# A change to a kernel

A Trainium2 kernel in raw Bass. Each change is traced through the code before it is run; then its result is given, and at the end why.

## The inputs

From the reference program:

~~~python
D_MODEL = 1024
BATCH = 1
SEQ = 256
DEPTH = 2
D_MIX = D_MODEL
HEAD_DIM = 64
A_HEADS = 6
A_DIM = A_HEADS * HEAD_DIM
IDX_HEADS = 4
IDX_DIM = 64
TOPK_MAX = 256
Q_BLOCK = 128
B_HEADS = 6
B_DK = 64
B_DV = 64
B_DIM = B_HEADS * B_DV
HGRN_CHUNK = 64
C_GROUPS = 4
C_DIM = D_MIX - A_DIM - B_DIM
C_GROUP_DIM = C_DIM // C_GROUPS
C_CHUNK = 128
ROPE_THETA = 10000.0
F_DENSE = 2816
N_EXPERTS = 8
TOP_K = 2
F_EXPERT = 3584
N_DENSE = (DEPTH + 1) // 2
N_MOE = DEPTH // 2
EPS = 1e-6
IN_WIDTHS = (A_DIM, HEAD_DIM, HEAD_DIM, IDX_HEADS * IDX_DIM, IDX_DIM, IDX_HEADS, B_HEADS * B_DK, B_HEADS * B_DK, B_HEADS * B_DV, B_HEADS * B_DV, 2 * C_DIM)
IN_DIM = sum(IN_WIDTHS)
NSA_HEADS = 6
NSA_KV_GROUPS = 2
NSA_REP = NSA_HEADS // NSA_KV_GROUPS
N_BRANCH = 3
CMP_LEN = 32
CMP_STRIDE = 16
CMP_HIDDEN = 2 * HEAD_DIM
SEL_BLOCK = 64
SEL_TOP_N = 16
WINDOW = 512
NSA_Q_BLOCK = 32
MLA_HEADS = 5
MLA_Q_RANK = 256
MLA_KV_RANK = 128
MLA_NOPE_DIM = 64
MLA_ROPE_DIM = 32
MLA_V_DIM = 64
def setup_inputs(seed=0):
    out = dict(first_inputs(seed))
    for name, value in second_inputs(seed + 1).items():
        if name != "x":
            out[name + "_2"] = value
    return out
def setup_inputs(seed=0):
    import zlib
    import numpy as np
    out = dict(_drawn_inputs(seed))
    spreads = {}
    factors = {'hgrn_out_norm': 5.238,
     'gmlp_vnorm_g': 7.005,
     'gmlp_vnorm_b': 5.12,
     'gmlp_b_s': 7.888,
     'ln1_gain_2': 2.981,
     'cmp_pos_k_2': 8.0,
     'cmp_pos_v_2': 11.847,
     'mla_q_norm_2': 8.0,
     'mla_kv_norm_2': 8.0,
     'ret_gn_gain_2': 6.437,
     'ln2_gain_2': 4.414}
    for name, (base, spread) in spreads.items():
        noise = np.random.default_rng([zlib.crc32(name.encode()), seed]).standard_normal(out[name].shape)
        drawn = base * np.exp(spread * noise) if base else spread * noise
        out[name] = __import__('jax').numpy.asarray(drawn.astype(out[name].dtype))
    for name, factor in factors.items():
        out[name] = (out[name] * factor).astype(out[name].dtype)
    return out
~~~

## The kernel

This version passes the check below. Parts that the changes do not touch are left out, as marked.

~~~python
from contextlib import ExitStack
import numpy as np
import concourse.bass as bass
from concourse import mybir
F32 = mybir.dt.float32
I32 = mybir.dt.int32
ALU = mybir.AluOpType
ACT = mybir.ActivationFunctionType
AX = mybir.AxisListType.X
P = 128
S = 256
D = 1024
KD = D // P
DEPTH = 2
HD = 64
# ... lines 16 to 21 left out
C = 16
NB = S // C
NCMP = 15
CONST = {}
def constants():
    parts = []
# ... lines 28 to 30 left out
    def add(name, a):
        a = np.asarray(a, np.float32)
        a = a.reshape(a.shape[0], -1)
        if a.shape[0] < P:
            a = np.concatenate([a, np.zeros((P - a.shape[0], a.shape[1]), np.float32)])
        CONST[name] = (sum(x.shape[1] for x in parts), a.shape[1])
        parts.append(a)
# ... lines 38 to 54 left out
    def rates(theta, dim, heads, at, width=P):
# ... lines 56 to 71 left out
    for h in range(5):
        g = np.log(1.0 - 2.0 ** (-5.0 - h))
        j = np.arange(P)[:, None]
        i = np.arange(S)[None, :]
        decay[:, h, :S] = np.where(i >= j, np.exp(np.maximum(i - j, 0) * g), 0.0)
# ... lines 77 to 82 stand in the diff
CONSTS = constants()
DECAY = CONST.pop("decay")
VEC, VEC_LOADS = {}, []
def vector_rows():
    at = [0, 0, 0]
    for tile, name, rows in ((0, "c", 8), (0, "g_norm_mix", 16), (0, "g_norm_ffn", 16), (0, "g_final", 8),
                             (0, "ln1_gain_2", 16), (0, "ln2_gain_2", 16), (0, "final_gain_2", 8),
                             (0, "mla_q_norm_2", 4), (0, "mla_kv_norm_2", 2), (0, "hgrn_lb_logits", 6),
                             (1, "b_ada", 96), (2, "cmp_pos_k_2", 32), (2, "cmp_pos_v_2", 32)):
# ... lines 92 to 94 left out
    for name, rows in (("onorm", 2), ("ret_gain", 6)):
# ... lines 96 to 108 left out
def stream_items():
    before = [("ada", 0, i) for i in range(4)]
    experts, after = [], []
# ... lines 112 to 123 stand in the diff
                out += [("gate", g), ("up", g)]
# ... lines 125 to 135 left out
    for layer in range(DEPTH):
# ... lines 137 to 155 left out
    def up(self, engine, *name):
        self.last[engine] = self.last.get(engine, 0) + 1
        if name:
            assert (engine, *name) not in self.names, name
            self.names[(engine, *name)] = self.last[engine]
        return 1
    def at(self, engine, *name):
        if self.known is None:
            return 1
        return self.known[(engine, *name)]
    def now(self, engine):
        return self.last[engine]
def program(nc, given, out, known, stop=None, dumps=None):
    count = Counts(known)
    up, at, now = count.up, count.at, count.now
    with ExitStack() as ctx:
        def sb(name, shape, dt=F32):
            return ctx.enter_context(nc.sbuf_tensor(name, shape, dt))
        def sem(name):
            return ctx.enter_context(nc.semaphore(name))
        ring = sb("ring", [P, SLOTS, SLOT])
        const = sb("const", list(CONSTS.shape))
        vec_rows = sb("vec_rows", [P, 3, P])
# ... lines 179 to 182 left out
        cond = sb("cond", [P, KD])
# ... lines 184 to 188 left out
        SCR = sb("scratch", [P, 13200])
        acc = ctx.enter_context(nc.psum_tensor("acc", [P, 4, 512], F32))
        wrk = ctx.enter_context(nc.psum_tensor("wrk", [P, 4, 512], F32))
        def K(name):
            o, n = CONST[name]
            return const[:, o:o + n]
# ... lines 195 to 209 left out
        params_landed = sem("params_landed")
        landed = [sem(f"landed{i}") for i in range(SLOTS)]
        freed_by_pe = sem("freed_by_pe")
        freed_by_dve = sem("freed_by_dve")
        pe_done, act_done = sem("pe_done"), sem("act_done")
        dve_done, pool_done = sem("dve_done"), sem("pool_done")
# ... lines 216 to 239 left out
                counts["up"] += ffn_groups(width)[item[-1]][1] // P
# ... lines 241 to 342 left out
        pos = SCR[:, 6800:6800 + 2 * S].bitcast(I32).rearrange("p (b t) -> p b t", b=2)
# ... lines 344 to 349 left out
        REST = slice(2 * P, CONSTS.shape[1])
        x_landed, c_landed, rest_landed = sem("x_landed"), sem("c_landed"), sem("rest_landed")
        vec_loads = [(vec_rows[r:r + rows, t, :], flat_rows(g[name])) for name, t, r, rows in VEC_LOADS if name != "c"]
# ... lines 353 to 361 left out
        block = ctx.enter_context(nc.Block())
        stops = {}
        def body_sync(sp):
# ... lines 365 to 374 left out
            if stop is None:
                sources = {"egate": g["moe_w_gate"], "eup": g["moe_w_up"], "edown": g["moe_w_down"]}
                groups = ffn_groups(F_EXPERT)
                with sp.Fori(0, NE) as e:
                    for i, item in enumerate(EXPERTS):
# ... lines 380 to 388 left out
                        src = sources[item[0]][0][e]
# ... lines 390 to 400 left out
        accv = acc[:, :, :].rearrange("p b (h t) -> p (b h) t", t=S)
        T0, T1 = slice(0, P), slice(P, S)
        ident, ones, headsum = K("ident"), K("ones"), K("headsum")
        rstd = mixT[:, 0, :]
        def settle(eng, name, s):
            eng.wait_ge(s, now(name))
        ang = carve(SCR, 7312, 4, S)
        turns = carve(SCR, 8336, 4, S)
        fpos = carve(SCR, 9360, 2, S)
# ... lines 410 to 431 stand in the diff
        def start_pe(pe):
# ... lines 433 to 435 left out
            for k in range(KD):
# ... lines 437 to 442 stand in the diff
            mm.then_inc(pe_done, up("pe", "vec"))
        def start_dve(dve):
            dve.memset(mixT[:, 7, :], 0.0).then_inc(dve_done, up("dve"))
            dve.memset(vec_rows[:, :, :], 0.0).then_inc(dve_done, up("dve", "rows cleared"))
# ... lines 447 to 453 stand in the diff
            dve.tensor_tensor(stat[:, 3:6], a0, stat[:, 0:3], ALU.subtract).then_inc(dve_done, up("dve"))
# ... lines 455 to 464 left out
# ... lines 465 to 470 stand in the diff
            for i, (b, rate) in enumerate(((0, "rate64"), (1, "rate64"), (1, "rate16"), (1, "rate32"))):
                dve.tensor_scalar(ang[:, i, :], fpos[:, b, :], K(rate), None, ALU.mult).then_inc(dve_done, up("dve"))
            settle(dve, "dve", dve_done)
            dve.tensor_scalar(turns, ang, float(1 / (2 * np.pi)), ROUND, ALU.mult, ALU.add).then_inc(dve_done, up("dve"))
# ... lines 475 to 486 left out
# ... lines 487 to 517 stand in the diff
            dve.wait_ge(pe_done, at("pe", "ada sum", last))
            a, b = 4 * first, 4 * last + 4
            dve.tensor_tensor(mods[:, 0, a:b], place, columns("b_ada", a, b - a), ALU.add).then_inc(dve_done, up("dve", "mods", 0, last))
# ... lines 521 to 547 left out
        def gain_dve(dve, l, j):
            sc, name = ((8, "g_norm_mix"), (32, "g_norm_ffn"))[j]
            settle(dve, "dve", dve_done)
            dve.scalar_tensor_tensor(gain[:, 2 * l + j, :], mods[:, l, sc:sc + 8], 1.0, columns(name, 8 * l, 8),
                                     ALU.add, ALU.mult).then_inc(dve_done, up("dve", "gain", l, j))
# ... lines 553 to 561 left out
        def norm_act(act, tag, x_ready, scale_of, shift_of, place=None, wait_scale=(), between=lambda: None):
# ... lines 563 to 593 left out
        def project_pe(pe, tag, plan, i, bank, bank_read):
            name, item, mode, cols, m, p0, places = plan[i]
# ... lines 596 to 599 left out
            for k in range(KD):
# ... lines 601 to 604 left out
                else:
                    t = T0 if mode == "t0" else T1
                    mm = pe.matmul(acc[:, bank, 0:m], hT[:, k, t], cols(k), start=(k == 0), stop=(k == KD - 1))
            if i + 1 == len(plan) or plan[i + 1][1] != item:
# ... lines 609 to 624 stand in the diff
                act.wait_ge(freed_by_pe, freeing(item))
            else:
                act.wait_ge(pe_done, at("pe", "proj", tag, name))
            n = S if mode == "f" else m
            lo, hi = (p0, p0 + m) if mode == "f" else (0, P)
            for j, (place, func, scale) in enumerate(places):
                act.activation(place, acc[lo:hi, bank, 0:n], func, scale=scale)\
                   .then_inc(act_done, up("act", "proj", tag, name) if j == len(places) - 1 else up("act"))
        rope_tmp = [SCR[:, 12176 + 256 * i:12176 + 256 * (i + 1)] for i in range(4)]
        def rope_tile_pe(pe, tag, entry, bank, bank_read, tile_ready):
            name, tile, turn, tab, p0, rows = entry
# ... lines 636 to 640 left out
        def rope_tile_dve(dve, tag, i, entry, bank, tile_ready):
            name, tile, turn, tab, p0, rows = entry
            a, b = rope_tmp[2 * (i % 2)][p0:p0 + rows], rope_tmp[2 * (i % 2) + 1][p0:p0 + rows]
            dve.wait_ge(*tile_ready)
            settle(dve, "dve", dve_done)
            dve.tensor_tensor(a, tile, table[p0:p0 + rows, tab, 0, :], ALU.mult).then_inc(dve_done, up("dve"))
            dve.wait_ge(pe_done, at("pe", "rope", tag, name))
            dve.tensor_tensor(b, acc[p0:p0 + rows, bank, 0:S], table[p0:p0 + rows, tab, 1, :], ALU.mult)\
               .then_inc(dve_done, up("dve"))
            settle(dve, "dve", dve_done)
            dve.tensor_tensor(tile, a, b, ALU.add).then_inc(dve_done, up("dve", "rope", tag, name))
# ... lines 652 to 698 left out
        Z = lambda o, *shape: carve(SCR, o, *shape)
        AT2 = 8448
        flat_h = hT[:, :, :].rearrange("p k t -> p (k t)")
# ... lines 702 to 768 left out
                    dve.tensor_tensor_reduce(out=a_score[tag[0]][u % 2][:, lo:hi], in0=wrk[:, u % 2, lo:hi], in1=b["mask"][:, lo:hi],
                                             scale=b["scale"], scalar=3 * NEG, op0=ALU.add, op1=ALU.max,
                                             accum_out=a_stat(u, 0)[:, t:t + 1]).then_inc(dve_done, up("dve"))
# ... lines 772 to 804 left out
            dve.tensor_copy(b["place"], acc[b["p0"]:b["p0"] + HD, head % 2, 0:S]).then_inc(dve_done, up("dve", "head out", tag, head))
# ... lines 806 to 827 left out
        b_q, b_kk, b_f, b_g = Z(0, 3, S), Z(768, 3, S), Z(1536, 3, S), Z(2304, 3, S)
        b_i, c_u, c_v = Z(3072, 2, 384), Z(3840, 2, S), Z(4352, 2, S)
        s_q, s_k, s_iq, s_ik = Z(4864, 3, S), Z(5632, 1, S), Z(5888, 2, S), Z(6400, 1, S)
# ... lines 831 to 833 left out
        def plan1(l):
            items = [("in1", l, i) for i in range(len(IN1))]
            w = [w_cols(items[i], b - a) for i, (a, b) in enumerate(IN1)]
            def cols(i, c, n):
                return lambda k: w[i][:, k, c:c + n]
# ... lines 839 to 846 stand in the diff
            plan += [(f"bf{j}", items[3], "f", cols(3, P * j, P), P, 0,
                      [(b_f[:, j, :], ACT.Sigmoid, 1.0), (b_kk[:, j, :], ACT.Sigmoid, -1.0)]) for j in range(3)]
            plan += [(f"bq{j}", items[2], "f", cols(2, P * j, P), P, 0, [(b_q[:, j, :], ACT.Copy, 1.0)]) for j in range(3)]
# ... lines 850 to 855 left out
            tiles = [("iq0", s_iq[:, 0, :]), ("iq1", s_iq[:, 1, :]), ("ik", s_ik[:, 0, :]), ("ak", s_k[:, 0, :])]
# ... lines 857 to 874 left out
        def index_dve(dve, l):
            for h in range(4):
                dve.wait_ge(act_done, at("act", "index", l, h))
                for t, (lo, hi) in enumerate(QT):
# ... lines 879 to 883 left out
# ... lines 884 to 889 stand in the diff
# ... lines 890 to 897 left out
            dve.tensor_tensor(s_mask, s_mask, K("causal"), ALU.add).then_inc(dve_done, up("dve", "mask", l))
        def branches1(l):
            out = []
            for h in range(6):
                p0, j = HD * (h % 2), h // 2
                out.append(dict(q=s_q[p0:p0 + HD, j, :], k=s_k[p0:p0 + HD, 0, :], v=lambda t: s_v[:, t, :], mask=s_mask,
# ... lines 904 to 910 stand in the diff
            return (s[:, 0:256], s[:, 256:512], s[:, 512:1024].rearrange("p (g s) -> p g s", g=4), s[0:1, 1024:1536],
                    s[:, 1536:2048].rearrange("p (g t) -> p g t", g=4))
        def gmlp_turn_pe(pe, l):
            g_row, b_row, ws, bs, wsT = gmlp_parts(l)
            pe.wait_ge(*landing(("gmlp", l)))
# ... lines 916 to 919 left out
        def gmlp_mix_pe(pe, l):
            g_row, b_row, ws, bs, wsT = gmlp_parts(l)
            pe.wait_ge(dve_done, at("dve", "wsT", l))
            pe.wait_ge(dve_done, at("dve", "cv", l))
            for j in range(2):
# ... lines 925 to 929 left out
                for p in range(2):
                    i, p0 = 2 * j + p, HD * p
                    mm = pe.matmul(acc[p0:p0 + HD, j, 0:S].rearrange("p (n t) -> p n t", n=2), ones[0:1, 0:HD],
                                   bs[:, i * P:(i + 1) * P].unsqueeze(1).broadcast_to([1, 2, P]), start=False, stop=True,
                                   skip_group_check=True)
# ... lines 935 to 949 left out
        def gmlp_norm_dve(dve, l):
            g_row, b_row, ws, bs, wsT = gmlp_parts(l)
# ... lines 952 to 956 left out
            dve.wait_ge(*landing(("gmlp", l)))
            settle(dve, "dve", dve_done)
# ... lines 959 to 964 stand in the diff
        def gmlp_out_dve(dve, l):
            for j in range(2):
                if j == 0:
                    dve.wait_ge(pe_done, at("pe", "mixed", l, 0))
                else:
                    dve.wait_ge(freed_by_pe, freeing(("gmlp", l)))
                dve.tensor_tensor(mixT[:, 6 + j, :], acc[:, j, 0:S], c_u[:, j, :], ALU.mult).then_inc(dve_done, up("dve", "c out", l, j))
        def grid(v):
            return v.rearrange("p a (b c) -> p (a b) c", c=C)
        NP3 = 3 * NB
        r_w = [b_kk, Z(6800, 3, S)]
# ... lines 976 to 986 stand in the diff
        def band_psum(j, half):
            n = C - j
            return wrk[:, 2 * (j % 2) + half, 0:24 * n]
        wrkv = wrk[:, :, :].rearrange("p b (h t) -> p (b h) t", t=S)
        def turn_values_pe(pe, l):
            pe.wait_ge(act_done, at("act", "proj", ("1", l), "bi1"))
# ... lines 993 to 1014 left out
        def kv_pe(pe, l, a):
            if a == 0:
# ... lines 1017 to 1042 stand in the diff
            pe.wait_ge(act_done, at("act", "o squares", l))
# ... lines 1044 to 1046 left out
        def turned_values_act(act, l):
            act.wait_ge(pe_done, at("pe", "v turned", l))
            act.activation(r_v, wrkv[:, 0:3, :], ACT.Copy).then_inc(act_done, up("act", "v", l))
# ... lines 1050 to 1084 left out
        def band_dve(dve, l, j):
# ... lines 1086 to 1097 left out
            if j:
                settle(dve, "dve", dve_done)
                dve.tensor_tensor(grid(r_o)[:, :, j:C], grid(r_o)[:, :, j:C], o, ALU.add)\
# ... lines 1101 to 1129 stand in the diff
            rt = r_t.rearrange("p a t -> p (a t)").rearrange("p (h n) -> p h n", h=2)
            dve.tensor_scalar(rt, wrk[:, 0:2, 0:384], 1.0 / HD, EPS, ALU.mult, ALU.add).then_inc(dve_done, up("dve", "o mean square", l))
        def head_norm_dve(dve, l):
            inverse_root_dve(dve, ("o root", l), r_t)
            settle(dve, "dve", dve_done)
            dve.tensor_tensor(r_o, r_o, r_t, ALU.mult).then_inc(dve_done, up("dve"))
# ... lines 1136 to 1226 left out
        def x_ready(l):
# ... lines 1228 to 1241 stand in the diff
                steps += names
            for j in range(C):
                steps += BESIDE_BANDS[l].get(j, ())
# ... lines 1245 to 1250 stand in the diff
                return act_done, at("act", "proj", ("1", l), "ak" if name == "ik" else name)
            if kind == "a":
                return act_done, at("act", "ada parts", int(name))
            if kind == "s":
                return dve_done, at("dve", "mods", 0, int(name))
            return dve_done, at("dve", "rope", ("1", l), name)
# ... lines 1257 to 1260 left out
        def plan1_place(l, name):
            plan = plan1(l)
            return plan, [entry[0] for entry in plan].index(name)
# ... lines 1264 to 1274 stand in the diff
                ada_vec_pe(pe, int(name), bank, bank_read)
            elif kind == "s":
                ada_sum_pe(pe, int(name), acc[:, bank, 0:4], bank_read)
            else:
                i, entry, ready = rope1_entry(l, name)
                rope_tile_pe(pe, ("1", l), entry, bank, bank_read, ready)
        def step1_act(act, l, step):
            n = number1(l, step)
# ... lines 1283 to 1301 stand in the diff
            tag = ("1", l)
# ... lines 1303 to 1311 stand in the diff
            for step in AFTER_INDEX:
                step1_pe(pe, l, step)
            def beside(u):
# ... lines 1315 to 1330 stand in the diff
                kv_pe(pe, l, a)
            items = out_items("out1", l)
# ... lines 1333 to 1342 left out
        def block1_act(act, l):
# ... lines 1344 to 1359 stand in the diff
            att_act(act, tag, branches1(l), beside)
            turned_values_act(act, l)
# ... lines 1362 to 1368 stand in the diff
            for a in range(3):
# ... lines 1370 to 1373 left out
                     None, [(dve_done, at("dve", "gain", l, 1))])
# ... lines 1375 to 1390 stand in the diff
                    gates_dve(dve, l)
            att_dve(dve, tag, branches1(l), beside)
            weigh_dve(dve, l, 0)
            for j in range(C):
                if j + 1 < C:
                    weigh_dve(dve, l, j + 1)
                if j == C - 2:
                    whole_decays_dve(dve, l)
# ... lines 1399 to 1415 stand in the diff
            head_norm_dve(dve, l)
            residual_dve(dve, ("mix", l), mod_col(l, 16), out_waits(tag, out_items("out1", l)))
# ... lines 1418 to 1467 left out
                dve.tensor_tensor(m_cmp[2 + t], m_cmp[2 + t], K("before").rearrange("p (a b) -> p a b", a=NE), ALU.mult)\
# ... lines 1469 to 1781 left out
            def cols(i, c, n):
                return lambda k: w[i][:, k, c:c + n]
# ... lines 1784 to 1897 left out
        STEPS = STEPS_FIRST + tuple(step for steps in BESIDE for step in steps)
# ... lines 1899 to 1986 left out
        UPPER = slice(HD, P)
# ... lines 1988 to 2181 left out
        def end_act(act):
            for t in range(2):
                act.wait_ge(pe_done, at("pe", "result", t))
                act.activation(y_tok[:, t, :], flat_acc[:, t * D:(t + 1) * D], ACT.Copy).then_inc(act_done, up("act", "result", t))
        @block.sync
        def _(sp):
            body_sync(sp)
            for t in range(2):
# ... lines 2190 to 2195 stand in the diff
            block1_act(act, 0)
            dense_act(act)
            block1_act(act, 1)
            route_act(act)
            experts_act(act)
            norm_act(act, ("between",), residual_of(("ffn", 1)), vec_cols("g_final", 0), None, xT)
            for l in range(DEPTH):
                block2_act(act, l)
            norm_act(act, ("end",), residual_of(("mlp", 1)), vec_cols("final_gain_2", 0), None)
            end_act(act)
        @block.tensor
        def _(pe):
            start_pe(pe)
            block1_pe(pe, 0)
            dense_pe(pe)
            block1_pe(pe, 1)
            route_pe(pe)
            experts_pe(pe)
            norm_pe(pe, ("between",))
            for l in range(DEPTH):
                block2_pe(pe, l)
            norm_pe(pe, ("end",))
            end_pe(pe)
        @block.vector
        def _(dve):
            start_dve(dve)
            block1_dve(dve, 0)
            dense_dve(dve)
            block1_dve(dve, 1)
            route_dve(dve)
            experts_dve(dve)
            experts_end_dve(dve)
            norm_dve(dve, ("between",))
            for l in range(DEPTH):
                block2_dve(dve, l)
            norm_dve(dve, ("end",))
# ... lines 2232 to 2249 left out
    _, count = written(None, arrays, _bacc)
    nc, _ = written(count.names, arrays, _bacc)
    r = _run(nc, [{f"in_{name}_dram": a for name, a in arrays.items()}], core_ids=[0])
    return r.results[0]["out_0_dram"]
~~~

## The check

Each version is built for the chip and then run in the instruction-level simulator with its race detector on. The run must end, and the outputs must be finite and agree with the reference within bounds. A version can fail by a data race, a semaphore race, a deadlock, NaN or inf, wrong values, a read of memory that it has not written, or a refusal by the build. The simulator fills memory that was never written with NaN and refuses most reads of bytes that still belong to an earlier tile.

## Change 1, to the kernel above

~~~diff
--- before.py
+++ after.py
@@ -77,6 +77,7 @@
         decay[:, h, S:] = decay[:, h, :P]
     CONST["decay"] = decay.reshape(P, -1).astype(np.float32)
     add("blocks", (np.arange(P)[:, None] // C) == np.arange(P // C)[None, :])
+    add("blocks4", ((np.arange(P)[:, None] // C) % 4) == np.arange(4)[None, :])
     add("slot_ids", np.broadcast_to(np.arange(S)[None, :], (P, S)))
     add("before", np.broadcast_to((np.arange(NE)[None, :] < np.arange(NE)[:, None]).reshape(1, -1), (P, NE * NE)))
     return np.concatenate(parts, 1).astype(np.float32)
@@ -112,12 +113,12 @@
     for layer in range(DEPTH):
         out = before
         for i in IN1_ORDER:
-            if layer == 0 and i == 5:
-                out += [("ada", 0, 4), ("ada", 0, 5), ("ada", 0, 6)]
+            if i == 5:
+                out += [("ada", 0, 4), ("ada", 0, 5)] * (layer == 0) + [("gmlp", layer)]
             out.append(("in1", layer, i))
         if layer == 0:
-            out += [("ada", 0, 7), ("ada", 0, 8), ("ada", 0, 9)]
-        out += [("gmlp", layer)] + [("out1", layer, h) for h in range(2)]
+            out += [("ada", 0, 6), ("ada", 0, 7), ("ada", 0, 8), ("ada", 0, 9)]
+        out += [("out1", layer, h) for h in range(2)]
         if layer == 0:
             groups = ffn_groups(F_DENSE)
             for g in range(len(groups)):
@@ -410,22 +411,25 @@
         TWO_PI_PARTS = (6.28125, 0.0019340515136718750, 2 * np.pi - 6.28125 - 0.0019340515136718750)
         ROUND = 12582912.0
         def start_act(act):
+            for b, name in enumerate(("positions", "positions_2")):
+                r = g[name]
+                act.dma_start(pos[:, b, :], bass.AP(tensor=r.tensor, offset=r.offset, ap=[[0, P], [1, S]])).then_inc(rest_landed, 16)
+            act.dma_start(const[:, REST], g["consts"][:, REST]).then_inc(rest_landed, 16)
             act.wait_ge(pe_done, at("pe", "c turned"))
             act.wait_ge(dve_done, at("dve", "rows cleared"))
             act.activation(cond_first, wrk[:, 0, 0:KD], ACT.Silu).then_inc(act_done, up("act"))
             act.activation(cond[:, :], wrk[:, 0, 0:KD], ACT.Silu).then_inc(act_done, up("act", "cond"))
-            for place, src in vec_loads:
-                act.dma_start(place, src).then_inc(params_landed, 16)
-            for b, name in enumerate(("positions", "positions_2")):
-                r = g[name]
-                act.dma_start(pos[:, b, :], bass.AP(tensor=r.tensor, offset=r.offset, ap=[[0, P], [1, S]])).then_inc(rest_landed, 16)
-            act.dma_start(const[:, REST], g["consts"][:, REST]).then_inc(rest_landed, 16)
             act.wait_ge(pe_done, at("pe", "x turned"))
             act.activation(xT[:, 0:4, :], accv[:, 0:4, :], ACT.Copy).then_inc(act_done, up("act"))
             act.activation(xT[:, 4:8, :], accv[:, 4:8, :], ACT.Copy).then_inc(act_done, up("act", "x"))
-        def tables_act(act):
+        def start_pool(pool):
+            pool.wait_ge(dve_done, at("dve", "rows cleared"))
+            for place, src in vec_loads:
+                pool.dma_start(place, src).then_inc(params_landed, 16)
+        def lower_act(act):
             act.wait_ge(dve_done, at("dve", "lower in"))
             act.activation(stat[:, 3:9], stat[:, 3:9], ACT.Exp).then_inc(act_done, up("act", "lower exp"))
+        def tables_act(act):
             act.wait_ge(dve_done, at("dve", "angles"))
             act.activation(table[:, :, 1, :], ang, ACT.Sin).then_inc(act_done, up("act"))
             act.activation(table[:, :, 0, :], turns, ACT.Sin).then_inc(act_done, up("act", "tables"))
@@ -437,6 +441,7 @@
                 for t in range(2):
                     mm = pe.transpose(accv[:, k, t * P:(t + 1) * P], xin[:, t, k * P:(k + 1) * P], ident)
             mm.then_inc(pe_done, up("pe", "x turned"))
+        def vec_pe(pe):
             pe.wait_ge(params_landed, PARAMS)
             for t in range(3):
                 mm = pe.transpose(wrk[:, 1, t * P:(t + 1) * P], vec_rows[:, t, :], ident)
@@ -447,7 +452,10 @@
         def vec_dve(dve):
             dve.wait_ge(pe_done, at("pe", "vec"))
             dve.tensor_copy(vec[:, :, :].rearrange("p a b -> p (a b)"), wrk[:, 1, 0:3 * P]).then_inc(dve_done, up("dve", "vec"))
-        def tables_dve(dve):
+            dve.wait_ge(act_done, at("act", "cond"))
+            dve.tensor_copy(cond_kept.rearrange("p k c -> p (k c)"), cond_wide.rearrange("p k c -> p (k c)")).then_inc(dve_done, up("dve", "cond kept"))
+            settle(dve, "dve", dve_done)
+        def lower_dve(dve):
             a0, a1 = columns("hgrn_lb_logits", 0, 3), columns("hgrn_lb_logits", 3, 3)
             dve.tensor_tensor(stat[:, 0:3], a0, a1, ALU.max).then_inc(dve_done, up("dve"))
             settle(dve, "dve", dve_done)
@@ -465,6 +473,8 @@
             dve.tensor_tensor(lower[:, 0, :], stat[:, 15:18], stat[:, 15:18], ALU.subtract).then_inc(dve_done, up("dve"))
             settle(dve, "dve", dve_done)
             dve.tensor_tensor(lower[:, 1, :], stat[:, 21:24], stat[:, 15:18], ALU.subtract).then_inc(dve_done, up("dve", "lower"))
+            settle(dve, "dve", dve_done)
+        def tables_dve(dve):
             dve.wait_ge(rest_landed, 48)
             dve.tensor_copy(fpos, pos).then_inc(dve_done, up("dve"))
             settle(dve, "dve", dve_done)
@@ -487,31 +497,35 @@
             dve.tensor_scalar(turns, turns, -1.0, float(np.pi / 2), ALU.mult, ALU.add).then_inc(dve_done, up("dve", "angles"))
         part_sum = [SCR[:, 12176 + 512 * i:12176 + 512 * (i + 1)] for i in range(2)]
         cond_wide = mixT[:, 7, :].rearrange("p (k c) -> p k c", c=32)
+        cond_kept = vec_rows[:, 0:2, :].rearrange("p a (k c) -> p (a k) c", c=32)
         cond_first = cond_wide[:, :, 0:1].rearrange("p k c -> p (k c)")
         def ada_vec_pe(pe, i, bank, bank_read):
             item = ("ada", 0, i)
             w = w_cols(item, 512)
             pe.wait_ge(act_done, at("act", "cond"))
+            weights = cond_wide if i < 4 else cond_kept
+            if i >= 4:
+                pe.wait_ge(dve_done, at("dve", "cond kept"))
             pe.wait_ge(*landing(item))
             if bank_read:
                 pe.wait_ge(*bank_read)
             for later in range(2):
                 for q in range(4):
                     k = 2 * q + later
-                    mm = pe.matmul(acc[32 * q:32 * q + 32, bank, :], cond_wide[:, k, :], w[:, k, :], start=not later, stop=bool(later),
+                    mm = pe.matmul(acc[32 * q:32 * q + 32, bank, :], weights[:, k, :], w[:, k, :], start=not later, stop=bool(later),
                                    skip_group_check=True)
             mm.then_inc(freed_by_pe, 1)
         def ada_vec_act(act, i, bank):
             act.wait_ge(freed_by_pe, freeing(("ada", 0, i)))
-            if i:
-                act.wait_ge(pe_done, at("pe", "ada sum", i - 1))
-            act.activation(part_sum[0], acc[:, bank, :], ACT.Copy).then_inc(act_done, up("act", "ada parts", i))
+            if i >= 2:
+                act.wait_ge(pe_done, at("pe", "ada sum", i - 2))
+            act.activation(part_sum[i % 2], acc[:, bank, :], ACT.Copy).then_inc(act_done, up("act", "ada parts", i))
         def ada_sum_pe(pe, i, place, place_read):
             pe.wait_ge(act_done, at("act", "ada parts", i))
             if place_read:
                 pe.wait_ge(*place_read)
             for j in range(4):
-                mm = pe.matmul(place[:, j:j + 1], part_sum[0][:, j * P:(j + 1) * P], ones[:, 0:1], start=True, stop=True,
+                mm = pe.matmul(place[:, j:j + 1], part_sum[i % 2][:, j * P:(j + 1) * P], ones[:, 0:1], start=True, stop=True,
                                skip_group_check=True)
             mm.then_inc(pe_done, up("pe", "ada sum", i))
         def ada_mods_dve(dve, first, last, place):
@@ -609,16 +623,16 @@
                 mm.then_inc(freed_by_pe, 1)
             else:
                 mm.then_inc(pe_done, up("pe", "proj", tag, name))
-        def project_pair_pe(pe, tag, plan, i, bank, bank_read):
-            entries = plan[i:i + 2]
+        def project_pair_pe(pe, tag, entries, bank, bank_read):
             for name, item, mode, cols, m, p0, places in entries:
                 pe.wait_ge(*landing(item))
-            pe.wait_ge(*bank_read)
+            if bank_read:
+                pe.wait_ge(*bank_read)
             for k in range(KD):
                 mms = [pe.matmul(acc[p0:p0 + m, bank, 0:S], cols(k), hT[:, k, :], start=(k == 0), stop=(k == KD - 1), skip_group_check=True)
                        for name, item, mode, cols, m, p0, places in entries]
-            mms[0].then_inc(freed_by_pe, 1)
-            mms[1].then_inc(pe_done, up("pe", "proj", tag, entries[1][0]))
+            for mm, entry in zip(mms, entries):
+                mm.then_inc(pe_done, up("pe", "proj", tag, entry[0]))
         def project_act(act, tag, plan, i, bank):
             name, item, mode, cols, m, p0, places = plan[i]
             if i + 1 == len(plan) or plan[i + 1][1] != item:
@@ -839,8 +853,8 @@
             def both(tile, scale=1.0):
                 return [(tile[HD * p:HD * p + HD, 0, :], ACT.Copy, scale) for p in range(2)]
             plan = [(f"iq{j}", items[1], "f", cols(1, P * j, P), P, 0, [(s_iq[:, j, :], ACT.Copy, 1.0)]) for j in range(2)]
+            plan += [("ik", items[1], "f", cols(1, 256, HD), HD, 0, both(s_ik))]
             plan += [(f"iw{t}", items[1], f"t{t}", cols(1, 320, 4), 4, 0, [(s_iw[:, t, :], ACT.Copy, 0.5)]) for t in range(2)]
-            plan += [("ik", items[1], "f", cols(1, 256, HD), HD, 0, both(s_ik))]
             plan += [("ak", items[0], "f", cols(0, 384, HD), HD, HD, both(s_k))]
             plan += [(f"aq{j}", items[0], "f", cols(0, P * j, P), P, 0, [(s_q[:, j, :], ACT.Copy, 1.0)]) for j in range(3)]
             plan += [(f"av{t}", items[0], f"t{t}", cols(0, 448, HD), HD, 0, [(s_v[:, t, :], ACT.Copy, 1.0)]) for t in range(2)]
@@ -884,6 +898,7 @@
                     ins.then_inc(dve_done, up("dve", "index", l, h) if t else up("dve"))
                 settle(dve, "dve", dve_done)
             dve.tensor_tensor(s_work, s_work, K("causal"), ALU.add).then_inc(dve_done, up("dve"))
+        def topk_dve(dve, l):
             for _ in range(TOPK // 8):
                 settle(dve, "dve", dve_done)
                 for t, (lo, hi) in enumerate(QT):
@@ -904,7 +919,8 @@
                                 kind="causal", scale=float(HD) ** -0.5, gate=None, first=True, last=True, p0=p0,
                                 place=mixT[p0:p0 + HD, j, :],
                                 ready=[(dve_done, at("dve", "rope", ("1", l), "aq2")), (act_done, at("act", "index", l, 3))] if h == 0 else [],
-                                mask_ready=[(dve_done, at("dve", "mask", l))] if h == 0 else []))
+                                mask_ready=[(dve_done, at("dve", "mask", l))] if h == 0 else [],
+                                v_ready=[bank1_read(l, FIRST_BESIDE, b) for b in range(2)] if h == 0 else []))
             return out
         def gmlp_parts(l):
             s = slot_of(("gmlp", l))
@@ -959,6 +975,8 @@
             dve.tensor_tensor(c_v, c_v, g_row.unsqueeze(1).broadcast_to([P, 2, S]), ALU.mult).then_inc(dve_done, up("dve"))
             settle(dve, "dve", dve_done)
             dve.tensor_tensor(c_v, c_v, b_row.unsqueeze(1).broadcast_to([P, 2, S]), ALU.add).then_inc(dve_done, up("dve", "cv", l))
+        def gmlp_turned_dve(dve, l):
+            g_row, b_row, ws, bs, wsT = gmlp_parts(l)
             dve.wait_ge(pe_done, at("pe", "ws turned", l))
             dve.tensor_tensor(wsT, acc[:, 0, :].rearrange("p (g t) -> p g t", g=4),
                               K("upper").unsqueeze(1).broadcast_to([P, 4, P]), ALU.mult).then_inc(dve_done, up("dve", "wsT", l))
@@ -976,11 +994,13 @@
         r_kdec, r_v = Z(7568, 3, S), Z(8336, 3, S)
         r_qw = [Z(9104, 768), Z(9872, 768)]
         r_t, r_p, r_o = Z(10640, 3, S), Z(11408, 3, S), mixT[:, 3:6, :]
-        r_state = [flat_h[:, 0:1024].rearrange("p (b v) -> p b v", v=HD), flat_h[:, 1024:2048].rearrange("p (b v) -> p b v", v=HD),
-                   Z(3840, NB, HD)]
+        r_state = [flat_h[:, 0:1024].rearrange("p (v b) -> p v b", b=NB), flat_h[:, 1024:2048].rearrange("p (v b) -> p v b", b=NB),
+                   Z(3840, HD, NB)]
         r_kT = Z(4864, 6, P)
-        r_pick = [Z(o, P // C, HD) for o in (5632, 6144, 12176, 12688)]
+        r_pick = [Z(o + 256 * i, 4, HD) for o in (5632, 12176) for i in range(4)]
         r_whole = stat[:, 64:64 + NP3].rearrange("p (a b) -> p a b", b=NB)
+        SCAN = HD // 2
+        r_wide = [Z(512 * a, SCAN, NB) for a in range(3)]
         def band(j):
             n = C - j
             return n, r_qw[j % 2][:, 0:NP3 * n].rearrange("p (a c) -> p a c", c=n)
@@ -1017,26 +1037,37 @@
                 pe.wait_ge(act_done, at("act", "kT", l))
             else:
                 pe.wait_ge(act_done, at("act", "kv", l, a - 1))
-            for n in range(4 * a, 4 * a + 4):
-                h, t = n % 4 // 2, n % 2
-                pe.wait_ge(dve_done, at("dve", "pick", l, n))
-                pe.matmul(acc[HD * h:HD * h + HD, 2 + t, :], r_kT[:, 2 * a + t, HD * h:HD * h + HD],
-                          r_pick[n % 4].rearrange("p b v -> p (b v)"), start=True, stop=True).then_inc(pe_done, up("pe", "kv", l, n))
+            pe.wait_ge(dve_done, at("dve", "pick", l, 4 * a + 3))
+            for t in range(2):
+                for turn in range(2):
+                    for h in range(2):
+                        r = HD * ((h + turn) % 2)
+                        mm = pe.matmul(acc[HD * h:HD * h + HD, 2 + r // HD, S * t:S * t + S], r_kT[r:r + HD, 2 * a + t, HD * h:HD * h + HD],
+                                       r_pick[(4 * a + 2 * h + t) % 8][r:r + HD].rearrange("p b v -> p (b v)"), start=True, stop=True,
+                                       skip_group_check=True)
+            mm.then_inc(pe_done, up("pe", "kv", l, a))
         def kv_act(act, l, a):
             if a == 2:
                 act.wait_ge(dve_done, at("dve", "c out", l, 1))
-            act.wait_ge(pe_done, at("pe", "kv", l, 4 * a + 3))
-            act.activation(r_state[a][:, 1:NB, :].rearrange("p b v -> p (b v)"),
-                           acc[:, 2:4, :].rearrange("p b n -> p (b n)")[:, 0:(NB - 1) * HD], ACT.Copy).then_inc(act_done, up("act", "kv", l, a))
+            act.wait_ge(pe_done, at("pe", "kv", l, a))
+            by_half = r_state[a].rearrange("p v (t r b) -> p r t b v", t=2, r=2)
+            for r in range(2):
+                act.activation(by_half[:, r], acc[:, 2 + r, :].rearrange("p (t b v) -> p t b v", t=2, v=HD), ACT.Copy)\
+                   .then_inc(act_done, up("act", "kv", l, a) if r else up("act"))
+        def wide_decays_pool(pool, l):
+            pool.wait_ge(dve_done, at("dve", "whole", l))
+            pool.wait_ge(act_done, at("act", "kdec", l))
+            for a in range(3):
+                pool.tensor_copy(r_wide[a], r_whole[:, a, :].unsqueeze(1).broadcast_to([P, SCAN, NB])).then_inc(pool_done, up("pool", "wide", l, a))
         def inter_pe(pe, l):
             for a in range(3):
                 pe.wait_ge(dve_done, at("dve", "states", l, a))
                 if a == 0:
                     pe.wait_ge(act_done, at("act", "kv", l, 2))
-                for b in range(NB):
+                for b in range(1, NB):
                     for h in range(2):
                         rows = slice(HD * h, HD * h + HD)
-                        mm = pe.matmul(accv[rows, 4 + a, b * C:(b + 1) * C], r_state[a][rows, b, :],
+                        mm = pe.matmul(accv[rows, 4 + a, b * C:(b + 1) * C], r_state[a][rows, :, b - 1],
                                        r_p[rows, a, b * C:(b + 1) * C], start=True, stop=True, skip_group_check=True)
                 mm.then_inc(pe_done, up("pe", "inter", l, a))
         def head_norm_pe(pe, l):
@@ -1101,29 +1132,31 @@
                    .then_inc(dve_done, up("dve", "band end", l) if j == C - 1 else up("dve"))
         def whole_decays_dve(dve, l):
             settle(dve, "dve", dve_done)
-            ends = r_p.rearrange("p a (b c) -> p a b c", c=C)[:, :, 0:NB - 1, C - 1:C]
+            ends = r_p.rearrange("p a (b c) -> p a b c", c=C)[:, :, 1:NB, C - 1:C]
+            dve.memset(r_whole[:, :, 0:1], 0.0).then_inc(dve_done, up("dve"))
             dve.tensor_copy(r_whole[:, :, 1:NB].unsqueeze(3), ends).then_inc(dve_done, up("dve"))
             settle(dve, "dve", dve_done)
-            dve.tensor_tensor(r_p, r_p, b_q, ALU.mult).then_inc(dve_done, up("dve"))
+            dve.tensor_tensor(r_p, r_p, b_q, ALU.mult).then_inc(dve_done, up("dve", "whole", l))
         def picks_dve(dve, l, a):
+            if a == 2:
+                dve.wait_ge(pe_done, at("pe", "kv", l, 0))
             for n in range(4 * a, 4 * a + 4):
                 h, t = n % 4 // 2, n % 2
-                if n >= 4:
-                    dve.wait_ge(pe_done, at("pe", "kv", l, n - 4))
-                dve.tensor_tensor(r_pick[n % 4], K("blocks").unsqueeze(2).broadcast_to([P, P // C, HD]),
-                                  b_i[:, t, (2 * a + h) * HD:(2 * a + h + 1) * HD].unsqueeze(1).broadcast_to([P, P // C, HD]),
+                dve.tensor_tensor(r_pick[n % 8], K("blocks4").unsqueeze(2).broadcast_to([P, 4, HD]),
+                                  b_i[:, t, (2 * a + h) * HD:(2 * a + h + 1) * HD].unsqueeze(1).broadcast_to([P, 4, HD]),
                                   ALU.mult).then_inc(dve_done, up("dve", "pick", l, n))
         def states_dve(dve, l, a):
-            dve.memset(r_state[a][:, 0, :], 0.0).then_inc(dve_done, up("dve"))
             dve.wait_ge(act_done, at("act", "kv", l, a))
-            for b in range(1, NB):
-                settle(dve, "dve", dve_done)
-                dve.scalar_tensor_tensor(r_state[a][:, b, :], r_state[a][:, b - 1, :], r_whole[:, a, b:b + 1], r_state[a][:, b, :],
-                                         ALU.mult, ALU.add).then_inc(dve_done, up("dve", "states", l, a) if b == NB - 1 else up("dve"))
+            dve.wait_ge(pool_done, at("pool", "wide", l, a))
+            wide = r_wide[a].rearrange("p v b -> p (v b)")
+            for i in range(HD // SCAN):
+                part = r_state[a][:, SCAN * i:SCAN * (i + 1), :].rearrange("p v b -> p (v b)")
+                dve.tensor_tensor_scan(part, wide, part, 0.0, ALU.mult, ALU.add)\
+                   .then_inc(dve_done, up("dve", "states", l, a) if i == HD // SCAN - 1 else up("dve"))
         def head_sum_dve(dve, l):
             for a in range(3):
                 dve.wait_ge(pe_done, at("pe", "inter", l, max(a, 1)))
-                dve.tensor_tensor(r_o[:, a, :], r_o[:, a, :], accv[:, 4 + a, :], ALU.add)\
+                dve.tensor_tensor(r_o[:, a, C:S], r_o[:, a, C:S], accv[:, 4 + a, C:S], ALU.add)\
                    .then_inc(dve_done, up("dve", "o", l) if a == 2 else up("dve"))
         def head_mean_dve(dve, l):
             dve.wait_ge(pe_done, at("pe", "o sums", l))
@@ -1228,14 +1261,14 @@
             return residual_of(("ffn", 0)) if l else (lambda k: (act_done, at("act", "x")))
         def act_from(wait_names):
             return lambda name: at("act", "proj", wait_names, name)
-        BEFORE_INDEX = ("p iq0", "p iq1", "p iw0", "p iw1", "p ik", "r iq0", "r iq1", "p aq0", "r ik", "p aq1")
-        AFTER_INDEX = ("p aq2", "p av0", "p av1", "p bf0", "r ak", "p bf1", "r aq0", "p bf2", "r aq1", "r aq2")
-        BESIDE_HEADS = (("p bq0",), ("p bq1",), ("p bq2",), ("p bi0",), ("p bi1",), ())
-        BESIDE_BANDS = ({0: ("p cv0",), 1: ("p cv1",), 2: ("p cu0",), 3: ("p cu1",), 4: ("a 4",), 5: ("p bg0", "s 4"), 6: ("a 5",),
-                         7: ("p bg1", "s 5"), 8: ("a 6",), 9: ("p bg2", "s 6"), 10: ("a 7",), 11: ("s 7", "a 8"), 12: ("s 8", "a 9"),
-                         13: ("s 9",)},
-                        {0: ("p cv0",), 1: ("p cv1",), 2: ("p cu0",), 4: ("p cu1",), 6: ("p bg0",), 8: ("p bg1",), 10: ("p bg2",)})
-        WS_TURNED_AT, WS_MIXED_AT = (11, 5), (14, 12)
+        BEFORE_INDEX = ("p iq0", "p iq1", "p ik", "r iq0", "p iw0", "r iq1", "p iw1", "r ik", "p aq0", "r ak")
+        AFTER_INDEX = ("p aq1", "r aq0", "p aq2", "r aq1", "p av0", "p av1", "p bf0", "p bf1", "p bf2", "r aq2")
+        BESIDE_HEADS = (("p bq0",), ("p bq1",), ("p bq2",), ("p bi0",), ("p bi1",), ("p cv0",))
+        BESIDE_BANDS = ({0: ("p cv1",), 1: ("p cu0",), 2: ("p cu1",), 3: ("a 4",), 4: ("s 4",), 5: ("a 5",), 6: ("p bg0", "s 5"), 8: ("p bg1",),
+                         9: ("p bg2",), 10: ("a 6",), 11: ("a 7", "s 6"), 12: ("a 8", "s 7"), 13: ("a 9", "s 8"), 14: ("s 9",)},
+                        {0: ("p cv1",), 1: ("p cu0",), 2: ("p cu1",), 5: ("p bg0",), 8: ("p bg1",), 9: ("p bg2",)})
+        STATS_AT, CENTRED_AT, WS_TURNED_AT, WS_MIXED_AT, PICKS_AT = 2, 4, 4, 7, 14
+        FIRST_BESIDE = len(BEFORE_INDEX) + len(AFTER_INDEX)
         def steps1(l):
             steps = BEFORE_INDEX + AFTER_INDEX
             for names in BESIDE_HEADS:
@@ -1245,6 +1278,11 @@
             return steps
         def number1(l, name):
             return steps1(l).index(name)
+        def bank1(n):
+            return n % 4 if n < FIRST_BESIDE else 2 + n % 2
+        def bank1_read(l, n, bank):
+            users = [i for i in range(n) if bank1(i) == bank]
+            return step1_read(l, users[-1]) if users else None
         def step1_read(l, n):
             kind, _, name = steps1(l)[n].partition(" ")
             if kind == "p":
@@ -1264,11 +1302,11 @@
         def step1_pe(pe, l, step):
             n = number1(l, step)
             kind, _, name = step.partition(" ")
-            bank, bank_read = 2 + n % 2, step1_read(l, n - 2) if n >= 2 else None
+            bank, bank_read = bank1(n), bank1_read(l, n, bank1(n))
             if kind == "p":
                 plan, i = plan1_place(l, name)
                 if name == "ik":
-                    project_pair_pe(pe, ("1", l), plan, i, bank, bank_read)
+                    project_pair_pe(pe, ("1", l), (plan[i], plan[plan1_place(l, "ak")[1]]), bank, bank_read)
                 else:
                     project_pe(pe, ("1", l), plan, i, bank, bank_read)
             elif kind == "a":
@@ -1283,19 +1321,19 @@
             kind, _, name = step.partition(" ")
             if kind == "p":
                 plan, i = plan1_place(l, name)
-                project_act(act, ("1", l), plan, i, 2 + n % 2)
+                project_act(act, ("1", l), plan, i, bank1(n))
                 if name == "ik":
-                    project_act(act, ("1", l), plan, i + 1, 2 + n % 2)
+                    project_act(act, ("1", l), plan, plan1_place(l, "ak")[1], bank1(n))
             elif kind == "a":
-                ada_vec_act(act, int(name), 2 + n % 2)
+                ada_vec_act(act, int(name), bank1(n))
         def step1_dve(dve, l, step):
             n = number1(l, step)
             kind, _, name = step.partition(" ")
             if kind == "r":
                 i, entry, ready = rope1_entry(l, name)
-                rope_tile_dve(dve, ("1", l), i, entry, 2 + n % 2, ready)
+                rope_tile_dve(dve, ("1", l), i, entry, bank1(n), ready)
             elif kind == "s":
-                ada_mods_dve(dve, int(name), int(name), acc[:, 2 + n % 2, 0:4])
+                ada_mods_dve(dve, int(name), int(name), acc[:, bank1(n), 0:4])
         ATTENDED, RECURRENT = (0, 1, 2, 6, 7), (3, 4, 5)
         head_mods = wrk[:, 2, 0:16]
         def block1_pe(pe, l):
@@ -1303,9 +1341,13 @@
             norm_pe(pe, ("mix", l))
             if l == 0:
                 pe.wait_ge(act_done, at("act", "x"))
-                for i in range(4):
-                    ada_vec_pe(pe, i, 2 + i % 2, (act_done, at("act", "ada parts", i - 2)) if i >= 2 else None)
-                    ada_sum_pe(pe, i, head_mods[:, 4 * i:4 * i + 4], None)
+                for i in range(5):
+                    if i < 4:
+                        ada_vec_pe(pe, i, 2 + i % 2, (act_done, at("act", "ada parts", i - 2)) if i >= 2 else None)
+                    if i == 3:
+                        vec_pe(pe)
+                    if i:
+                        ada_sum_pe(pe, i - 1, head_mods[:, 4 * i - 4:4 * i], None)
             for step in BEFORE_INDEX:
                 step1_pe(pe, l, step)
             index_pe(pe, l)
@@ -1315,16 +1357,14 @@
                 for step in BESIDE_HEADS[u]:
                     step1_pe(pe, l, step)
             att_pe(pe, tag, branches1(l), beside)
-            if l == 0:
-                pe.wait_ge(rest_landed, 48)
             turn_values_pe(pe, l)
             for j in range(C):
                 band_pe(pe, l, j)
                 for step in BESIDE_BANDS[l].get(j, ()):
                     step1_pe(pe, l, step)
-                if j == WS_TURNED_AT[l]:
+                if j == WS_TURNED_AT:
                     gmlp_turn_pe(pe, l)
-                if j == WS_MIXED_AT[l]:
+                if j == WS_MIXED_AT:
                     gmlp_mix_pe(pe, l)
             turn_keys_pe(pe, l)
             for a in range(3):
@@ -1344,16 +1384,17 @@
             tag = ("1", l)
             def head_parts():
                 if l == 0:
+                    tables_act(act)
                     for i in range(4):
                         ada_vec_act(act, i, 2 + i % 2)
-                        if i == 1:
-                            tables_act(act)
             norm_act(act, ("mix", l), x_ready(l), gain_col(2 * l), mod_col(l, 0), None, [(dve_done, at("dve", "gain", l, 0))], head_parts)
             for step in BEFORE_INDEX:
                 step1_act(act, l, step)
             index_act(act, l)
             for step in AFTER_INDEX:
                 step1_act(act, l, step)
+            if l == 0:
+                lower_act(act)
             def beside(u):
                 for step in BESIDE_HEADS[u]:
                     step1_act(act, l, step)
@@ -1362,7 +1403,7 @@
             for j in range(C):
                 for step in BESIDE_BANDS[l].get(j, ()):
                     step1_act(act, l, step)
-                if j == WS_TURNED_AT[l]:
+                if j == STATS_AT:
                     root_act(act, at("dve", "cv variance", l), ("cv root", l), stat[:, 20:22])
                 block_keys_act(act, l, j)
             turned_keys_act(act, l)
@@ -1375,16 +1416,20 @@
         def block1_dve(dve, l):
             tag = ("1", l)
             if l == 0:
-                vec_dve(dve)
+                tables_dve(dve)
             norm_dve(dve, ("mix", l))
             if l == 0:
-                tables_dve(dve)
+                vec_dve(dve)
                 ada_mods_dve(dve, 0, 3, head_mods)
                 gain_dve(dve, 0, 0)
             for step in BEFORE_INDEX:
                 step1_dve(dve, l, step)
             index_dve(dve, l)
             for step in AFTER_INDEX:
+                if step == "r aq2":
+                    topk_dve(dve, l)
+                    if l == 0:
+                        lower_dve(dve)
                 step1_dve(dve, l, step)
             def beside(u):
                 if u == 1:
@@ -1399,17 +1444,22 @@
                 band_dve(dve, l, j)
                 for step in BESIDE_BANDS[l].get(j, ()):
                     step1_dve(dve, l, step)
-                if j == WS_TURNED_AT[l]:
+                if j == STATS_AT:
                     gmlp_stats_dve(dve, l)
-                if j == WS_TURNED_AT[l] + 1:
+                if j == CENTRED_AT:
                     gmlp_norm_dve(dve, l)
-                if j == WS_MIXED_AT[l]:
-                    if l == 0:
-                        gain_dve(dve, 0, 1)
+                if j == WS_TURNED_AT + 1:
+                    gmlp_turned_dve(dve, l)
+                if j == WS_MIXED_AT + 1:
                     gmlp_out_dve(dve, l)
-            for a in range(3):
-                picks_dve(dve, l, a)
-            for a in range(3):
+                if j == PICKS_AT:
+                    picks_dve(dve, l, 0)
+                    picks_dve(dve, l, 1)
+            if l == 0:
+                gain_dve(dve, 0, 1)
+            states_dve(dve, l, 0)
+            picks_dve(dve, l, 2)
+            for a in range(1, 3):
                 states_dve(dve, l, a)
             head_sum_dve(dve, l)
             head_mean_dve(dve, l)
@@ -2190,6 +2240,11 @@
                 sp.wait_ge(act_done, at("act", "result", t))
                 sp.dma_start(out[0, t * P:(t + 1) * P, :], y_tok[:, t, :]).then_inc(out_landed, 16)
             sp.wait_ge(out_landed, 32)
+        @block.gpsimd
+        def _(pool):
+            start_pool(pool)
+            for l in range(DEPTH):
+                wide_decays_pool(pool, l)
         @block.scalar
         def _(act):
             start_act(act)
~~~

### Trace

1. The hunks in order.
 - Constants: `blocks4` adds four columns.
 - Stream: `gmlp` moves before `in1 5`; `ada 6` moves after it.
 - Start: position and `REST` loads go first on ACT; `vec_loads` move to a Pool queue; `lower_act`, `vec_pe`, `lower_dve` are split out.
 - `cond_kept` lies in `vec_rows[:, 0:2]`; `part_sum` alternates.
 - `project_pair_pe`: increments change and the pair is `ik`, `ak`.
 - Plan order, `topk_dve`, `v_ready` and `gmlp_turned_dve` change.
 - State layout is `[v, b]`; eight picks; `r_wide`; new `kv_pe`, `kv_act`, `wide_decays_pool`, `inter_pe`, `states_dve` and `head_sum_dve`.
 - Step tables, `bank1`, `bank1_read`, block drivers, and a gpsimd block.

2. Vector rows. `start_pool` waits for `rows cleared` before its DMAs, `vec_pe` waits `params_landed, PARAMS`, and `vec_dve` waits PE `vec`. The copy into `cond_kept` therefore follows the transposes reading `vec_rows`, and it waits for ACT `cond`. It is 8 x 32 = 256 columns into 2 x 128. `ada_vec_pe` with i >= 4 waits `cond kept`, so overwriting mixT row 7 at band 8 no longer matters to ada 6 to 9.

3. Tables earlier. `tables_dve` waits `rest_landed, 48`, matching three DMAs, and now writes columns 7312 to 9872 before `norm_dve`. Could it overwrite `xin` or norm scratch still in use? Their places are in left-out lines; nothing printed puts them there. The removed PE wait on `rest_landed` is replaced transitively: `tables_dve` precedes `gain`, which `norm_act` needs before hT exists.

4. Head ada loop. PE runs vec0; vec1, sum0; vec2, sum1; vec3, `vec_pe`, sum2; sum3. ACT parts2 waits sum0 and parts3 waits sum1, both earlier on PE, and each part goes to the other half. `tables_act` waits `angles`, which precedes `norm_dve`. No cycle. `vec_pe` writes wrk bank 1 after `norm_pe`; the norm's bank is left out.

5. Freeing order. `ik` and `ak` now increment only `pe_done`. `ik` is followed in the plan by `iw0` of the same item, and `ak` by `aq0`, so `project_act` takes its pe_done branch for both. Item 1 is freed at `iw1`, item 0 at `av1`. Later frees on layer 0: ada 4 at band 3, ada 5 at 5, gmlp at 7, bg2 at 9, ada 6 to 9 at 10 to 13. The stream reads ada 4, 5, gmlp, in1 5, ada 6 to 9: it agrees if item 5 is `bg`, which the old step order also implies. `gmlp_turn_pe` at band 4 precedes a 5, but only the landing of `gmlp` is required, not the release of ada 5.

6. Banks. BEFORE and AFTER have ten steps each, so `FIRST_BESIDE` is 20. Step 0 writes bank 0, step 2 bank 2, step 3 bank 3, with no earlier user. Are older reads open? On layer 0, PE waited ACT `x`, and ada sums 2 and 3 waited the part reads. On layer 1 the hT inputs follow the residual. Step 20 uses bank 2, last user 18 (`bf2`); step 42 bank 2, last user 40 (`s 7`); step 43 bank 3, last user 41. Attention values use banks 0 and 1, last touched by `bf0` and `bf1`, whose ACT reads precede the softmax on the ACT queue, whatever the unseen code does with `v_ready`.

7. Lower and topk. DVE does `r aq0` and `r aq1` before `topk_dve`, then `lower_dve`, which waits ACT `lower exp`. ACT reaches `lower_act` after `bf2`. PE's bank reads there are steps 11 and 13 (DVE ropes already done), so no circle forms.

8. gmlp. Stats at DVE loop 2, centred at 4, wsT at 5, mix on PE at 7, output at 8. `root_act` at 2 precedes its reader at 4. `gmlp_mix_pe` waits `wsT` and `cv`, both issued by loop 5. `cv0` now writes c_v during attention; attention's scratch map is left out, while 3840 to 4864 is disjoint from the printed q and k tiles.

9. Picks. Eight tiles of 256 columns cover 5632 to 6656 and 12176 to 13200. The second range overlaps `part_sum`. At loop 14 DVE first executes `s 9`, which waits PE `ada sum 9`; the tensor-engine page of the Trainium skill states that matmuls complete in program order, so sum 8 is finished too. Picks 8 to 11 wait `kv 0`, which read tiles 0 to 3.

10. kv matmuls. For t=0: h0 r=0 goes to bank 2, h1 r=64 to bank 3, then h0 r=64 to bank 3, h1 r=0 to bank 2. Each row tile keeps its own bank, and nothing accumulates, so repeated `start=True` loses nothing. Row p belongs to block 8t + 4(r/64) + g; `(t r b)` in `by_half` gives the same number. N is 256. Prior users of banks 2 and 3 are closed by ACT `kT` order and by pick 3 following `s 9`.

11. Scan. `whole[b]` becomes block b's own decay, with column 0 cleared. Flattened v by b, 32 x 16 = 512 columns, the scan resets at each v because its factor is zero; the second half starts at 0.0. state[b] is now after block b. `inter_pe` uses b-1 from b=1, and `head_sum_dve` adds only `C:S`, skipping the block that starts from zero. In-place operands coincide exactly, so no element is overwritten before its read.

12. `r_wide` occupies 0 to 1536, over b_q and b_kk. Pool waits DVE `whole`, which follows weigh 15 and the last printed b_q read, and ACT `kdec` for the r_w[0] readers. `states_dve` waits `wide`. Pool touches SBUF only. r_state[2] ends at 4864, where r_kT begins, and `kv_act` still waits `c out`.

13. ada on bands. a 8 at 12 waits sum 6 at 11; a 9 at 13 waits sum 7 at 12; `s 7` waits DVE mods 6 from loop 11. `gain_dve(0, 1)` needs mods 32 to 39, from ada 8 and 9, and follows the loop.

14. Weighing: no printed line yields a certain fault. The riskiest new access is Pool's overwrite of b_q and b_kk, closed by the waits on `whole` and `kdec`. Residual doubt sits in the earlier table writes and in c_v during attention, against scratch not printed. The forecast is a pass.

Verdict before the run: it passes the check (chance of passing: 77 in 100).

### Result

The version passed the check. It also gave the right result on a Trainium2 chip.

## Why change 1 passed

A near version failed with a data race:

~~~text
RaceCondition: Single-core race (core 0)
WRITE(scratch) without proper synchronization with prior op READ(scratch) which is Activation instruction #107, but this WRITE is only synchronized with Activation instructions through #106.
Prior Instruction I-718 : ACT Activation wait:S[dve_done]>=259 out=[dt.float32@scratch_set+7569:[[13200, 128], [16, 48]]] in=[dt.float32@scratch_set+783:[[13200, 128], [16, 48]], 0, 1, 0] func=ActivationFunctionType.Copy  update:S[act_done]++1
Current Instruction I-494 :  PL TensorCopy out=[dt.float32@scratch_set+512:[[13200, 128], [1, 512]]] in=[dt.float32@stat_set+80:[[128, 128], [0, 32], [1, 16]]]  update:S[pool_done]++1
~~~

From that version to this one:

~~~diff
--- before.py
+++ after.py
@@ -1043,5 +1043,5 @@
                     for h in range(2):
                         r = HD * ((h + turn) % 2)
-                        mm = pe.matmul(acc[HD * h:HD * h + HD, 2 + t, 4 * r:4 * r + S], r_kT[r:r + HD, 2 * a + t, HD * h:HD * h + HD],
+                        mm = pe.matmul(acc[HD * h:HD * h + HD, 2 + r // HD, S * t:S * t + S], r_kT[r:r + HD, 2 * a + t, HD * h:HD * h + HD],
                                        r_pick[(4 * a + 2 * h + t) % 8][r:r + HD].rearrange("p b v -> p (b v)"), start=True, stop=True,
                                        skip_group_check=True)
@@ -1051,9 +1051,11 @@
                 act.wait_ge(dve_done, at("dve", "c out", l, 1))
             act.wait_ge(pe_done, at("pe", "kv", l, a))
-            act.activation(r_state[a][:, :, 1:NB].rearrange("p v b -> p b v"),
-                           acc[:, 2:4, :].rearrange("p b n -> p (b n)")[:, 0:(NB - 1) * HD].rearrange("p (b v) -> p b v", v=HD), ACT.Copy)\
-               .then_inc(act_done, up("act", "kv", l, a))
+            by_half = r_state[a].rearrange("p v (t r b) -> p r t b v", t=2, r=2)
+            for r in range(2):
+                act.activation(by_half[:, r], acc[:, 2 + r, :].rearrange("p (t b v) -> p t b v", t=2, v=HD), ACT.Copy)\
+                   .then_inc(act_done, up("act", "kv", l, a) if r else up("act"))
         def wide_decays_pool(pool, l):
             pool.wait_ge(dve_done, at("dve", "whole", l))
+            pool.wait_ge(act_done, at("act", "kdec", l))
             for a in range(3):
                 pool.tensor_copy(r_wide[a], r_whole[:, a, :].unsqueeze(1).broadcast_to([P, SCAN, NB])).then_inc(pool_done, up("pool", "wide", l, a))
@@ -1063,8 +1065,8 @@
                 if a == 0:
                     pe.wait_ge(act_done, at("act", "kv", l, 2))
-                for b in range(NB):
+                for b in range(1, NB):
                     for h in range(2):
                         rows = slice(HD * h, HD * h + HD)
-                        mm = pe.matmul(accv[rows, 4 + a, b * C:(b + 1) * C], r_state[a][rows, :, b],
+                        mm = pe.matmul(accv[rows, 4 + a, b * C:(b + 1) * C], r_state[a][rows, :, b - 1],
                                        r_p[rows, a, b * C:(b + 1) * C], start=True, stop=True, skip_group_check=True)
                 mm.then_inc(pe_done, up("pe", "inter", l, a))
@@ -1131,5 +1133,5 @@
         def whole_decays_dve(dve, l):
             settle(dve, "dve", dve_done)
-            ends = r_p.rearrange("p a (b c) -> p a b c", c=C)[:, :, 0:NB - 1, C - 1:C]
+            ends = r_p.rearrange("p a (b c) -> p a b c", c=C)[:, :, 1:NB, C - 1:C]
             dve.memset(r_whole[:, :, 0:1], 0.0).then_inc(dve_done, up("dve"))
             dve.tensor_copy(r_whole[:, :, 1:NB].unsqueeze(3), ends).then_inc(dve_done, up("dve"))
@@ -1145,8 +1147,6 @@
                                   ALU.mult).then_inc(dve_done, up("dve", "pick", l, n))
         def states_dve(dve, l, a):
-            dve.memset(r_state[a][:, :, 0:1], 0.0).then_inc(dve_done, up("dve"))
             dve.wait_ge(act_done, at("act", "kv", l, a))
             dve.wait_ge(pool_done, at("pool", "wide", l, a))
-            settle(dve, "dve", dve_done)
             wide = r_wide[a].rearrange("p v b -> p (v b)")
             for i in range(HD // SCAN):
@@ -1157,5 +1157,5 @@
             for a in range(3):
                 dve.wait_ge(pe_done, at("pe", "inter", l, max(a, 1)))
-                dve.tensor_tensor(r_o[:, a, :], r_o[:, a, :], accv[:, 4 + a, :], ALU.add)\
+                dve.tensor_tensor(r_o[:, a, C:S], r_o[:, a, C:S], accv[:, 4 + a, C:S], ALU.add)\
                    .then_inc(dve_done, up("dve", "o", l) if a == 2 else up("dve"))
         def head_mean_dve(dve, l):
~~~

The easiest place to break is Pool's new write of `r_wide`, columns 0 to 1536 of scratch, over `b_q` (0 to 768) and `b_kk` (768 to 1536). DVE and ACT both read those bytes, on separate queues.

`pool.wait_ge(dve_done, at("dve", "whole", l))` covers `b_q`: its increment sits on `dve.tensor_tensor(r_p, r_p, b_q, ALU.mult)`. It says nothing of ACT's last reads of `b_kk`. `pool.wait_ge(act_done, at("act", "kdec", l))` covers those.

The near version lacked that second wait, and its message names the pair. ACT's Copy I-718 reads from column 783, step 16, 48 elements, inside `b_kk`, and writes from 7569, inside `r_kdec`. Pool's TensorCopy I-494 writes 512 to 1023, which is `r_wide[1]`. Pool was synchronised only through Activation #106; the read is #107. The rule, from the message, is that an overwrite must be ordered after the earlier read. That the `kdec` increment is on or after #107 is likely; its line is left out, but the race is gone.

The same diff also gives each row half its own PSUM bank (`2 + r // HD`); the Trainium skill's PSUM page forbids two row tiles in one bank and quadrant at once. It also shifts the decays to `1:NB`. The message reports neither.

The trace in hindsight. The forecast was right. Step 12 decided it: the `whole` and `kdec` waits are the ones that order Pool's write.

Step 5 says "gmlp at 7" among the frees; the last printed read of a gmlp part, `bs`, is indeed PE's in `gmlp_mix_pe` at band 7, so that stands. Step 6 recounts right on layer 0: 20 + 6 head steps + 18 band steps makes 44 steps, numbered 0 to 43. Step 42 (`s 8`) uses bank 2 after step 40 (`s 7`), and step 43 (`s 9`) uses bank 3 after step 41 (`a 9`).

Steps 3, 4, 5, 6 and 8 rested partly on left-out lines. The simulator pass settles the doubts over `xin`, the norm's bank and `c_v` during attention for the simulator; the chip run gave the right result.

To carry over. When a new engine overwrites reused scratch, list the last reader of every byte on each other engine, and check that the writer's waits cover each of those readers, directly or transitively, not one alone.
